# One transformer layer step: two attention branches, gated merge, and SwiGLU feed-forward

A Trainium2 kernel in Tile, and a series of changes to it. Each change is traced through the code, then its result is given.

The kernel runs 512 prompt tokens and 32 sample tokens through an index-selected attention branch and a second attention branch, a gated merge, an output projection and a feed-forward layer. Activations lie transposed in SBUF as `KD` = 8 columns of 128 features by `TOK` = 544 tokens, and the operands of the projection matmuls are split into a rounded part and a remainder so that three TensorE products carry the precision. `Weights`, `Pairs` and `DownPairs` stream weights by DMA into staging tiles and split them on ScalarE, GpSimd and VectorE, while Python generators interleave the attention streams. Head outputs, gates and branch products pass through DRAM tiles such as `o_d`, `gate_d` and `bprod_d`. Tile tracks every read and write and places the semaphores, tags with fixed `bufs` bound the slots, and `keep_in_program_order` pins chosen instructions.

## The inputs

The reference program's inputs, by name, type and shape:

~~~text
x_prompt: float32 [1, 512, 1024]
x_sample: float32 [8, 4, 1024]
cache_kv_a: float32 [1, 80, 128, 2, 2, 64]
cache_k_idx: float32 [1, 80, 128, 64]
cache_kv_b: float32 [1, 80, 128, 2, 8, 64]
page_table: int32 [8, 8]
w_in: float32 [1, 1024, 4936]
w_br_a: float32 [1, 512, 1024]
w_br_b: float32 [1, 512, 1024]
w_o: float32 [1, 1024, 1024]
norm_attn: float32 [1, 1024]
norm_ffn: float32 [1, 1024]
w_ffn_gate: float32 [1, 1024, 2816]
w_ffn_up: float32 [1, 1024, 2816]
w_ffn_down: float32 [1, 2816, 1024]
norm_final: float32 [1024]
~~~

## The kernel

This version passes the check below. Parts that the changes do not touch are left out, as marked.

~~~python
from contextlib import ExitStack
from itertools import cycle
import numpy as np
import concourse.bass as bass
import concourse.tile as tile
from concourse import mybir
from concourse.bass import ds
from concourse._compat import with_exitstack
F32 = mybir.dt.float32
F32R = mybir.dt.float32r
BF16 = mybir.dt.bfloat16
I32 = mybir.dt.int32
AF = mybir.ActivationFunctionType
OP = mybir.AluOpType
PSUM = bass.MemoryType.PSUM
P = 128
T = 512
NS = 32
TOK = T + NS
D = 1024
KD = D // P
NSEQ = 8
TS = 4
PAST = 1024
NPG = 8
DFF = 2816
KF = DFF // P
EPS = 1e-6
NEG = -1.0e30
BAN = -3.0e38
TAKEN = -3.3e38
NKEY = PAST + NS
CH = NKEY // 3
C_QA, C_KA, C_VA, C_QI, C_KI = 0, 512, 640, 768, 1280
C_QB, C_KB, C_VB, C_GA, C_GB = 1352, 1864, 2376, 2888, 3912
U8 = mybir.dt.uint8
F16 = mybir.dt.float16
NSEL = 256
def host_consts():
    pos = np.concatenate([np.arange(T), np.tile(PAST + np.arange(TS), NSEQ)]).astype(np.float32)
# ... lines 41 to 67 left out
class Weights:
    def __init__(self, nc, pool, ahead=1, stages=2):
        self.nc, self.pool, self.ahead, self.stages = nc, pool, ahead, stages
        self.extra = self.limit = self.low = None
        self.groups, self.tiles = [], []
        self.staged, self.ready = {}, {}
        self.next_stage = self.next_split = self.next_use = 0
    def add(self, parts, widths):
        g = len(self.groups)
        self.groups.append((parts, sum(widths), len(widths)))
        o = 0
        for w in widths:
            self.tiles.append((g, o, w))
            o += w
    def _stage(self, g):
        parts, width, _ = self.groups[g]
        nk = sum(a.shape[0] // P for a in parts)
        st = self.pool.tile([P, nk, width], F32, tag="wst", name="wst", bufs=self.stages)
        k = 0
        for a in parts:
            m = a.shape[0] // P
            self.nc.sync.dma_start(st[:, k:k + m, :], a.rearrange("(k p) c -> p k c", p=P))
            k += m
        self.staged[g] = st
    def _split(self, i):
        g, o, w = self.tiles[i]
        st = self.staged[g][:, :, o:o + w]
        nk = st.shape[1]
        pool, n = (self.extra[0], 1) if self.extra and self.extra[1](i) else (self.pool, 2)
        h = pool.tile([P, nk, w], F32R, tag="wh", name="wh", bufs=n)
        self.nc.scalar.activation(h, st, AF.Copy)
        l = pool.tile([P, nk, w], F32R, tag="wl", name="wl", bufs=n)
        if self.low is None:
            for k in (slice(0, nk // 2), slice(nk // 2, nk)):
                self.nc.gpsimd.tensor_sub(l[:, k], st[:, k], h[:, k].bitcast(F32))
        else:
            self.low.tensor_sub(l, st, h.bitcast(F32))
        self.ready[i] = (h, l)
    def prime(self, upto=None):
        while self.next_stage < min(len(self.groups), upto or self.stages):
            self._stage(self.next_stage)
            self.next_stage += 1
    def advance(self):
# ... lines 111 to 116 left out
        last = self.next_split == len(self.tiles) or self.tiles[self.next_split][0] != g
        if last and self.next_stage < (len(self.groups) if self.limit is None else self.tiles[self.limit][0]):
            self._stage(self.next_stage)
            self.next_stage += 1
    def take(self):
        i = self.next_use
        self.next_use += 1
        while self.next_split < (len(self.tiles) if self.limit is None else self.limit) and self.next_split <= i + self.ahead:
            self.advance()
        return self.ready.pop(i)
HN = TOK // 2
PLAIN = 16, 17
COLS = [f for f in range(KF) if f not in PLAIN]
DOWN = (0, 5), (5, 10)
KQ = (KF - DOWN[-1][-1]) // 2
class Pairs:
    FIRST = ("A11", "S1", "A12", "S2", "S3", "S4", "A22")
    REST = ("A11", "S2", "S1", "A12", "S3", "S4", "A22")
    STAGE = "S4"
    ON_POOL = "A12", "A22"
    def __init__(self, nc, pools, mats, pairs):
        self.nc, self.pools, self.mats = nc, pools, mats
        self.count = {}
        self.order = [(j, name) for j in range(pairs) for name in (self.REST if j else self.FIRST)]
        self.pairs = pairs
        self.raw, self.sums, self.ready = {}, {}, []
        self.staged = self.made = 0
        self.cuts = range(2)
    def _tile(self, tag, dt):
# ... lines 146 to 149 left out
        for (pool, _), b in zip(self.pools, bufs):
            if n < b:
                w = 4 * HN if pool is self.pools[0][0] else 8 * P
                t = pool.tile([P, w], dt, tag=tag, name=tag, bufs=b)
                return t[:, :8 * P].rearrange("p (g k c) -> p g k c", g=2, k=4)
# ... lines 155 to 184 left out
    def make(self):
# ... lines 186 to 198 left out
        if name in self.ON_POOL:
            for g in self.cuts:
                self.nc.gpsimd.tensor_sub(l[:, g], src[:, g], h[:, g].bitcast(F32))
        else:
            self.nc.vector.tensor_sub(l, src, h.bitcast(F32))
        self.ready.append((h, l))
    def take(self):
        while self.made < len(self.order) and len(self.ready) < 2:
            self.make()
            if self.order[self.made - 1][1] == self.STAGE and self.staged < self.pairs:
                self.stage()
        return self.ready.pop(0)
class DownPairs(Pairs):
    FIRST = Pairs.REST
    ON_POOL = "A11", "A12", "A22"
    def __init__(self, nc, pool, sums, places, w):
        super().__init__(nc, [(sums, {"ws": 3}), (pool, {"wst": 3, "wh": 2, "wl": 2})], w, KD // 2)
        self.places = places
        self.cuts = slice(0, KQ // 2), slice(KQ // 2, KQ)
    def _tile(self, tag, dt):
        n = self.count.get(tag, 0)
        self.count[tag] = n + 1
        if tag == "wst" and n % 6 < 3:
            return self.places[n % 6]
        pool, bufs = next((pool, b[tag]) for pool, b in self.pools if tag in b)
        return pool.tile([P, KQ, P], dt, tag=tag, name=tag, bufs=bufs)
    def stage(self):
        j = self.staged
        self.staged += 1
        for name in ("A11", "A21", "A22", "A12"):
            t = self._tile("wst", F32)
            c, k = (2 * j + int(name[1]) - 1) * P, (DOWN[-1][-1] + (int(name[2]) - 1) * KQ) * P
            self.nc.sync.dma_start(t, self.mats[k:k + KQ * P, c:c + P].rearrange("(k p) c -> p k c", p=P))
            self.raw[j, name] = t
def chain(gens):
    for g in gens:
        yield from g
K_COST = 0.34
S_COST = 200
H_COST = 65
D_COST = 174
TK_N = 80
LEAD = 2
W_LAT = 8
D_LAT = 6.0
G_LAT = 8.0
H_LAG = 2
KV_B = 6
KH_B = 4
NB = 8
@with_exitstack
def hybrid_step(ctx: ExitStack, tc: tile.TileContext, x_prompt, x_sample, cache_kv_a, cache_k_idx, cache_kv_b,
# ... lines 251 to 253 left out
    S = lambda t: t.bitcast(F32)
    def opened(name, bufs=1, **kw):
        st = ExitStack()
        return st.enter_context(tc.tile_pool(name=name, bufs=bufs, reuse_waits="tile", **kw)), st
    cpool = ctx.enter_context(tc.tile_pool(name="cpool", bufs=1))
    wpool = ctx.enter_context(tc.tile_pool(name="wpool", bufs=2))
    dram = ctx.enter_context(tc.tile_pool(name="dram", bufs=1, space=bass.MemoryType.DRAM))
    xk, xk_end = opened("xk", side="right")
    wk, wk_end = opened("wk", side="right")
    def log_exp():
        return nc.scalar.preload_act_table_set("natural_log_exp_and_others")
    log_exp()
    ident = cpool.tile([P, P], F32, name="ident")
    gains = cpool.tile([P, 2, KD], F32, name="gains")
# ... lines 268 to 270 left out
    x_sb = xp.tile([P, 5, D], F32, name="x_sb")
    def load_x(x, tiles):
        for i in tiles:
            eng = nc.scalar if i == 1 else nc.sync
            if i < 4:
                eng.dma_start(x[:, i, :], x_prompt[0, i * P:(i + 1) * P, :])
            else:
                eng.dma_start(x[:NS, i, :], x_sample.rearrange("n t d -> (n t) d"))
# ... lines 279 to 283 left out
    W = Weights(nc, wpool, stages=3)
    NG1 = 2
    GATES = [c0 + m * P for m in range(KD) for c0 in (C_GA, C_GB)]
# ... lines 287 to 314 left out
    cosT = rr.tile([P, 2, TOK], F32, name="cosT")
    nc.sync.dma_start(cosT.rearrange("p a b -> p (a b)"), c_rope)
    sinT, cosT = cosT[:, 1, :], cosT[:, 0, :]
    pt = cpool.tile([1, NSEQ * NPG], I32, name="pt")
    nc.sync.dma_start(pt, page_table.rearrange("(o a) b -> o (a b)", o=1))
    pg = cpool.tile([NPG, NSEQ], I32, name="pg")
# ... lines 321 to 324 left out
    masks = cpool.tile([P, 3 * P + 3 * NS + 1], F32, name="masks")
    nc.sync.dma_start(masks, c_masks[:, :3 * P + 3 * NS + 1])
    pgf = cpool.tile([NPG, NSEQ], F32, name="pgf")
# ... lines 328 to 330 left out
    cmb = xp.tile([P, 6 * P], F32, name="cmb")
    nc.sync.dma_start(cmb, c_masks[:, 3 * P + 3 * NS + 1:])
    mb = cpool.tile([P, 5 * P], BF16, name="mb")
    nc.vector.tensor_copy(mb, cmb[:, :5 * P])
    group = cpool.tile([P, P], F16, name="group")
# ... lines 336 to 338 left out
    identb = cpool.tile([P, P], BF16, name="identb")
    nc.gpsimd.tensor_copy(identb, ident)
    eps_t = cpool.tile([P, 1], F32, name="eps_t")
    nc.vector.memset(eps_t, EPS)
    ones = cpool.tile([P, P], F32, name="ones")
    nc.vector.memset(ones, 1.0)
    issued = []
    def page(dst, src, n, j, pat_):
        def go():
            r = nc.sync.value_load(pt[0:1, n * NPG + j:n * NPG + j + 1], min_val=0, max_val=src.shape[0] - 1)
            return nc.sync.dma_start(dst, src[ds(r, 1)].rearrange(pat_))
        if len(issued) >= 8:
            with tc.issue_after(issued[-8].ins):
                issued.append(go())
        else:
            issued.append(go())
    def gather(dst, src, n):
        nc.gpsimd.indirect_dma_start(out=dst, out_offset=None, in_=src,
                                     in_offset=bass.IndirectOffsetOnAxis(ap=rowid[:, n:n + 1], axis=0))
    V = {"wide": True, "banks": cycle([])}
    V["psum"], psum_end = opened("pmm", space=PSUM)
    def bank(tag, bufs):
        return V["psum"].tile([P, 512], F32, tag=tag, name=tag, bufs=bufs)
# ... lines 362 to 366 left out
    xh = xk.tile([P, KD, TOK], F32R, name="xh")
    xl = xk.tile([P, KD, TOK], F32R, name="xl")
    ms = cpool.tile([P, 5], F32, name="ms")
    rs = cpool.tile([P, 5], F32, name="rs")
# ... lines 371 to 374 left out
    def turned(x, f, k, ps):
        for o, i in enumerate(parts[f]):
            m = P if i < 4 else NS
            nc.tensor.transpose(ps[:, o * P:o * P + m], x[:m, i, k * P:(k + 1) * P], ident[:m, :m])
        return ps[:, :halves[f].stop - halves[f].start]
    def normed(i):
        m = P if i < 4 else NS
        sq = xp.tile([P, D], F32, tag="sq", name="sq", bufs=2)
# ... lines 383 to 390 left out
    def columns(f):
        hs = halves[f]
        for k in range(KD):
            px = turned(x_sb, f, k, next(px_banks)())
            nc.scalar.activation(xh[:, k, hs], px, AF.Copy, scale=gains[:, 0, k:k + 1])
            nc.vector.scalar_tensor_tensor(xl[:, k, hs], px, gains[:, 0, k:k + 1], S(xh[:, k, hs]), op0=OP.mult, op1=OP.subtract)
            yield
# ... lines 398 to 409 left out
    rowid = cpool.tile([P, NSEQ], I32, name="rowid")
    nc.vector.tensor_scalar(rowid, prow[:, :NSEQ], masks[:, 2 * P + 3 * NS:2 * P + 3 * NS + 1], None, op0=OP.add)
    xp_end.close()
    V["banks"], many = cycle([mm, zb, acc, acc]), cycle([mm, zb, acc, acc, lts, lts])
    def pieces(w, a, nk, m=P):
        (wh, wl), (ah, al) = w, a
        for f, hs in enumerate(halves):
# ... lines 417 to 422 left out
            yield hs, ps
    def product(w, a, nk, m=P):
        return (part for part in pieces(w, a, nk, m) if part)
    def place(b):
        return (t[:, 4 * (1 - b):4 * (2 - b), :] for t in (xh, xl))
# ... lines 428 to 438 left out
    def row(name, shape=(P, TOK), dt=F32):
        pool, bufs = V.get("rows", (rp if name == "y" else rr, (2, 2, 2, 1)))
        return pool.tile(list(shape), dt, tag="row" + name, name="row" + name, bufs=bufs["ywhl".index(name)])
    def scaled(scale=1.0):
        y = row("y")
        def use(hs, ps):
            nc.scalar.activation(y[:, hs], ps, AF.Copy, scale=scale)
        yield from proj(use)
        return y
    def rope(m=P, scale=1.0, also=None):
        y = row("y")
        def use(hs, ps):
            nc.scalar.activation(y[:m, hs], ps[:m], AF.Copy, scale=scale)
            if also is not None:
                also(hs, ps)
# ... lines 454 to 462 left out
    def split_act(y, m=P):
        h = row("h", (P, T), F32R)
        nc.vector.tensor_copy(h[:m], y[:m, :T])
        l = row("l", (P, T), F32R)
        nc.gpsimd.tensor_sub(l[:m], y[:m, :T], S(h[:m]))
        return h, l
    def token_major(y, m, prompt_dst, sample_dst):
# ... lines 470 to 476 left out
        sk = rr.tile([NS, P], F32, tag="sk", name="sk", bufs=2)
# ... lines 478 to 487 left out
    work_p = [wk.tile([P, (i + 1) * P], F32, name=f"work{i}") for i in range(1, 4)]
    mask_p = work_p
    score_s = wk.tile([NS, NKEY], F32, name="score_s")
    part = NKEY // 4
    score4 = wk.tile([P, part], F32, name="score4")
    ge4 = wk.tile([P, part], U8, name="ge4")
    tied_s = wk.tile([NS, NKEY], U8, name="tied_s")
    mask_s = wk.tile([NS, NKEY], BF16, name="mask_s")
    qsm = wk.tile([P, 4, NS], F32, name="qsm")
    knew = wk.tile([P, 2, 4, NS], F32R, name="knew")
    vnew = [wk.tile([NS, 4, P], F32R, name=f"vnew{v}") for v in range(2)]
    qad = wk.tile([P, 8, NS], F32, name="qad")
    nc.gpsimd.memset(qad, 0.0)
    kanew = [wk.tile([P, NS], F32R, name=f"kanew{v}") for v in range(2)]
    vanew = wk.tile([NS, 2, P], F32R, name="vanew")
    stacked = cpool.tile([64, NS], F32, name="stacked")
    nc.vector.tensor_add(stacked, ident[:64, :NS], ident[:64, NS:2 * NS])
    o_s = [wk.tile([P, 4, NS], F32, name=f"os{v}") for v in range(2)]
    o_d = [dram.tile([P, 4, T], F32, name=f"od{v}") for v in range(2)]
    q_d = dram.tile([4, 2, P, T], F32, name="q_d")
    qa_d = dram.tile([4, 2, P, T], F32, name="qa_d")
    k_d = dram.tile([8, 64, 2, T], F32, name="k_d")
    v_d = dram.tile([4, P, 4, 2, P], F32, name="v_d")
    ka_d = dram.tile([2, P, T], F32, name="ka_d")
    va_d = dram.tile([2, P, 4, P], F32, name="va_d")
    gate_d = dram.tile([P, 2 * KD, TOK], F32, name="gate_d")
    bprod_d = dram.tile([P, KD, TOK], F32, name="bprod_d")
    def rounds(w, m, count):
        for _ in range(count):
            m8 = cpool.tile([P, 8], F32, tag="m8", name="m8", bufs=4)
            nc.vector.max(out=m8[:m], in_=w)
            nc.vector.match_replace(out=w, in_to_replace=m8[:m], in_values=w, imm_value=TAKEN)
            yield 0
    def topk_sample():
        for g in range(4):
            nc.sync.dma_start(score4[g * NS:(g + 1) * NS, :], score_s[:, g * part:(g + 1) * part])
        cand = cpool.tile([P, 1], I32, tag="cand", name="cand", bufs=3)
        nc.gpsimd.memset(cand, 0)
        for bit in range(31, -1, -1):
            cnt = cpool.tile([P, 1], F16, tag="cnt", name="cnt", bufs=2)
# ... lines 528 to 532 left out
            new = cpool.tile([P, 1], I32, tag="cand", name="cand", bufs=3)
# ... lines 534 to 542 left out
        more = cpool.tile([NS, 2], F32, name="more")
# ... lines 544 to 553 left out
    def topk_prompt():
        for i in (1, 2, 3):
            yield from rounds(work_p[i - 1], P, 16)
            nc.vector.tensor_scalar(mask_p[i - 1], work_p[i - 1], -3.2e38, -NEG, op0=OP.is_gt, op1=OP.mult)
# ... lines 558 to 561 left out
    wi_d = dram.tile([8, NS], F32, name="wi_d")
# ... lines 563 to 575 left out
        def index_weights(hs, ps):
            nc.vector.tensor_scalar(wiT[:, hs], ps[64:72], float(8 ** -0.5 * 64 ** -0.5), None, op0=OP.mult)
# ... lines 578 to 593 left out
    def dense_qb():
        for j in range(4):
            y = yield from scaled(0.125)
            nc.vector.tensor_copy(qsm[:, j, :], y[:, T:TOK])
            for v, t in enumerate(split_act(y)):
                nc.sync.dma_start(q_d[j, v], S(t))
            yield 0.1
# ... lines 601 to 609 left out
    def dense_vb():
        for j in range(4):
# ... lines 612 to 616 left out
            vs = hp.tile([P, 4, 2, P], F32R, tag="vs", name="vs", bufs=2)
# ... lines 618 to 654 left out
    def dense_gates(which):
        for i in which:
            y = yield from scaled()
            nc.sync.dma_start(gate_d[:, i, :], y)
            yield 0.1
    def idx_gather(n):
        V["kraw", n] = raw = V["ip"].tile([P, 4, P], F32, tag="kraw", name="kraw", bufs=2)
        gather(raw.rearrange("p s d -> p (s d)"), kidx, n)
    def idx_keys(n):
# ... lines 664 to 667 left out
        kt = ip.tile([P, 4, P], F32, tag="kti", name="kti", bufs=2)
# ... lines 669 to 677 left out
    def idx_sample():
        ip = V["ip"]
        qs, qbi, kinew, khh, kll, wiT, wtok, wrow = V["idx"]
        sTi = ip.tile([P, NPG + 1, NS], F32, name="sTi")
        for p in range(4):
            sp = lat()
            rl = ip.tile([P, 2, NPG, 8, TS], F32, tag="rli", name="rli", bufs=2)
# ... lines 685 to 702 left out
        rl = ip.tile([P, 2, NPG, 8, TS], F32, tag="rli", name="rlin", bufs=2)[:NS, 0]
# ... lines 704 to 732 left out
    def weights_out(src, i, pt):
        tp = lat()
        for k in range(i + 1):
            nc.tensor.transpose(tp[:, k * P:(k + 1) * P], src[:, k * P:(k + 1) * P], ident)
        tpv = tp.rearrange("p (k t) -> p k t", k=4)[:, :i + 1, :]
        hi, lo = (t[:, :i + 1, i % 2, :] for t in pt)
        nc.scalar.activation(hi, tpv, AF.Copy)
        nc.vector.tensor_sub(lo, tpv, S(hi))
    def values_out(pool, stat, half, pt, dst, e, direct=None):
# ... lines 742 to 749 left out
        tmp = pool.tile([P, 2 * P], F32, tag="tmp", name="tmp", bufs=2)
# ... lines 751 to 759 left out
    def staged(heads, scores, weights, values):
        units = [(hd, i) for hd in heads for i in range(4)]
        out = {}
        for k in range(len(units) + H_LAG + 1):
# ... lines 764 to 770 left out
            if u > 0 and units[u - 1][1] % 2:
                values(*units[u - 1])
                yield 0.4 + 0.2 * units[u - 1][1]
    def twice(dst, src):
        for r in (slice(0, 64), slice(64, P)):
            nc.sync.dma_start(dst[r], src)
    def two_parts(dst, src, e):
        for v, r in enumerate((slice(0, 64), slice(64, P))):
            nc.sync.dma_start(dst[r], src[v, e * 64:e * 64 + 64, :])
    def sb_load(hd):
        hp = V["hp"]
        j = hd // 2
        q = hp.tile([P, T], F32R, tag="qq", name="qq", bufs=2)
        kk = hp.tile([P, 2, T], F32R, tag="kk", name="kk", bufs=2)
# ... lines 785 to 787 left out
        if hd % 2 == 0:
            V["v", j] = hp.tile([P, 4, 2, P], F32R, tag="vs", name="vs", bufs=2)
            nc.sync.dma_start(S(V["v", j]), v_d[j])
    def sb_first(hd, i):
# ... lines 792 to 804 left out
        b = hp.tile([P, T], F32, tag="b", name="b", bufs=H_LAG + 1)
        if "g" not in V:
            V["g"] = cycle([hp.tile([P, T + 1], F32, name=f"g{k}") for k in range(2)])
# ... lines 808 to 816 left out
    def sb_second(hd, i, b):
        hp = V["hp"]
        if i % 2 == 0:
            V["sbp", i // 2] = [hp.tile([P, i + 2, 2, P], F32R, tag=f"pt{i}", name="pt", bufs=2) for _ in range(2)]
        weights_out(b, i, V["sbp", i // 2])
    def sb_third(hd, i):
        vs = V["v", hd // 2]
        values_out(V["hp"], lambda k: vs[:, k, hd % 2, :], i // 2, V["sbp", i // 2], o_d[1][:, hd // 2, :], hd % 2)
    def dsa_load(hd):
        q = V["dp"].tile([P, T], F32R, tag="qq", name="qqa", bufs=2)
        two_parts(S(q), qa_d[hd // 2], hd % 2)
        V["dsaq", hd] = q
    def dsa_first(hd, i):
# ... lines 830 to 839 left out
        sm = dp.tile([P, T], F32, tag="sm", name="sm", bufs=H_LAG + 1)
        mx = dp.tile([P, 3], F32, tag="mx", name="mx", bufs=6)
# ... lines 842 to 847 left out
    def dsa_second(hd, i, sm):
        dp = V["dp"]
        if i % 2 == 0:
            V["dsap", i // 2] = [dp.tile([P, i + 2, 2, P], F32R, tag=f"pt{i}", name="pt", bufs=2) for _ in range(2)]
        weights_out(sm, i, V["dsap", i // 2])
    placed = {}
    def dsa_third(hd, i):
        if hd % 2 == 0 and i == 1 and "free" in V:
            placed[hd // 2] = [t[:, hd // 2, :] for t in place(0)]
        direct = placed.get(hd // 2)
        va = V["kv_a"][1]
        c, e = hd // 4, hd % 2
        values_out(V["dp"], lambda k: va[:, k, c, e * 64:e * 64 + 128], i // 2, V["dsap", i // 2], o_d[0][:, hd // 2, :], e, direct)
    def sum_parts(pool, dst, ps, n, most=None):
        t = pool.tile([64, 2 * P + NS], F32, tag="half", name="half", bufs=2)
        nc.scalar.activation(t[:, :n], ps[64:, :n], AF.Copy)
        if most is None:
            nc.vector.tensor_add(dst, ps[:64, :n], t[:, :n])
        else:
            nc.vector.tensor_tensor_reduce(dst, ps[:64, :n], t[:, :n], 1.0, BAN, OP.add, OP.max, most)
    rows = {}
    def sb_sample():
        sp_ = V["sp"]
        qb = sp_.tile([P, 1160], F32R, name="qb")
        nc.gpsimd.memset(S(qb), 0.0)
        def keys(p, c, b, jj):
            if jj == 0:
                V["kp"] = []
                for pg in (2 * c, 2 * c + 1):
                    raw = V["kv"].tile([P, 512], F32, tag="kv", name="kb", bufs=KV_B)
# ... lines 878 to 885 left out
            kk = sp_.tile([P, 2, 2, 2 * P + NS], F32R, tag="kk", name="kk", bufs=KH_B)
# ... lines 887 to 891 left out
        def queries(p):
            for e in range(2):
                r = slice(e * 64, e * 64 + 64)
                src = qsm[r, :, p * 8:(p + 1) * 8].rearrange("p j (n t) -> p n j t", n=2)
                hi, lo = (qb[r, c + e * 4:c + e * 4 + 1088].rearrange("p (n j c) -> p n j c", n=2, j=4)[:, :, :, :TS]
                          for c in (0, 64))
                nc.vector.tensor_copy(hi, src)
                nc.vector.tensor_sub(lo, src, S(hi))
# ... lines 900 to 927 left out
        def weights(g, zr):
            nc.vector.tensor_add(zr[:, PAST:], zr[:, PAST:], sbnew[:, g, :])
            r = sp_.tile([P, NKEY], F32, tag="sg", name="sbg", bufs=1)
# ... lines 931 to 936 left out
            a2 = sp_.tile([P, NPG + 1, 4, 2, NS], F32R, tag="a2", name="a2", bufs=1)
# ... lines 938 to 952 left out
        def values(g):
            a2 = V["a2"]
            before = None
            for n4 in range(4):
                n = 4 * g + n4
                o = acc()
                for pg in range(NPG + 1):
                    if pg < NPG:
                        raw = V["kv"].tile([P, 512], F32, tag="kv", name="vb", bufs=KV_B)
                        page(raw, kvb[:, :, 1], n, pg, "o s h d -> s (o h d)")
                        vv = sp_.tile([P, 2, 512], F32R, tag="kk", name="vv2", bufs=KH_B)
# ... lines 964 to 976 left out
                ot = sp_.tile([64, 512], F32, tag="sg", name="ot", bufs=1)
# ... lines 978 to 992 left out
        for g in range(2):
            zr = sp_.tile([P, NKEY], F32, tag="zr", name="zr", bufs=1)
# ... lines 995 to 997 left out
    def keys_values(pool, p):
        raws = [pool.tile([P, NPG, 2, P], F32, tag="kav", name="kav", bufs=2) for _ in range(2)]
        for b in range(2):
            gather(raws[b].rearrange("p s c d -> p (s c d)"), kva, 2 * p + b)
        return raws
    def dsa_sample():
        dp = V["ds"]
        stat = []
        for v in range(2):
            t = dp.tile([P, 2, P], F32R, name=f"qap{v}")
            nc.gpsimd.memset(S(t), 0.0)
            stat.append(t)
        def keys(c, raws):
# ... lines 1011 to 1015 left out
            kh = dp.tile([P, 2, 2 * P + NS], F32R, tag="kah", name="kah", bufs=2)
            kl = dp.tile([P, 2, 2 * P + NS], F32R, tag="kal", name="kal", bufs=2)
# ... lines 1018 to 1031 left out
        def scores(p, raws):
# ... lines 1033 to 1039 left out
            sr = dp.tile([64, NKEY], F32, tag="sr", name="sr", bufs=2)
            mx = dp.tile([64, 8], F32, tag="mxs", name="mxs", bufs=2)
# ... lines 1042 to 1054 left out
        def value_parts(raw, j0):
            t = dp.tile([P, 4, 2, P], F32R, tag="va2", name="va2", bufs=3)
            src = raw[:, j0:j0 + 4, 1, :]
            nc.scalar.activation(t[:, :, 0, :], src, AF.Copy)
            nc.gpsimd.tensor_sub(t[:, :, 1, :], src, S(t[:, :, 0, :]))
            return t
        def values(p, raws):
            sr = V["sr", p]
            pT = dp.tile([P, NPG + 1, 2, 2, NS], F32R, tag="pT", name="pT", bufs=1)
# ... lines 1064 to 1085 left out
            ot = dp.tile([64, 4 * P], F32, tag="oa", name="oa", bufs=1)
# ... lines 1087 to 1094 left out
            for c in range(2):
                for e in range(2):
                    dst = o_s[0][e * 64:e * 64 + 64, 2 * c:2 * c + 2, p * 8:(p + 1) * 8]
                    nc.vector.tensor_copy(dst.rearrange("p j (n t) -> p j n t", n=2),
                                          ov[c * 64:c * 64 + 64, 4 * c + e:4 * c + 4:2])
        raws = V["raws"]
# ... lines 1101 to 1109 left out
    def steps(gen, budget):
        while budget > 0:
            c = next(gen, None)
            if c is None:
                return False
            budget -= c
        return True
# ... lines 1117 to 1119 left out
    V["rows"] = ip, (3, 2, 2, 2)
    W.extra, W.ahead = (ip, lambda i: i % 3 == 1), 2
    V["idx"] = (ip.tile([P, 8, T], F32R, name="qs"), ip.tile([P, 8, 2, 8, TS], F32, name="qbi"),
                ip.tile([P, NS], F32, name="kinew"), ip.tile([P, T], F32R, name="khh"), ip.tile([P, T], F32R, name="kll"),
                ip.tile([8, TOK], F32, name="wiT"), ip.tile([P, 4, 8], F32, name="wtok"), ip.tile([P, 8, NS], F32, name="wrow"))
    nc.gpsimd.memset(V["idx"][1], 0.0)
    for k, _ in enumerate(dense_idx()):
        if k in (20, 37):
            idx_gather(k // 20)
        if k == 60:
            W.ahead = 1
    W.extra = None
    del V["rows"]
    for _ in chain([idx_prompt(), idx_sample()]):
# ... lines 1134 to 1142 left out
    V["wide"] = False
    def heads_load(b, j):
        h, l = place(b)
        nc.sync.dma_start(S(l[:, j, :T]), o_d[b][:, j, :])
    def heads_out(b, j):
        h, l = place(b)
        nc.scalar.activation(h[:, j, :T], S(l[:, j, :T]), AF.Copy)
        (nc.vector if j % 2 else nc.gpsimd).tensor_sub(l[:, j, :T], S(l[:, j, :T]), S(h[:, j, :T]))
    def samples_out(b):
        h, l = place(b)
        nc.scalar.activation(h[:, :, T:], o_s[b], AF.Copy)
        nc.vector.tensor_sub(l[:, :, T:], o_s[b], S(h[:, :, T:]))
    def branch_product(b):
        return product(W.take(), place(b), 4)
    def branch_b():
        while not (V.get("sb_heads") and V.get("sb_samples")):
            yield 0.3
        for j in range(4):
            heads_load(1, j)
        V["free"] = True
        samples_out(1)
        yield 2.0
        for j in range(4):
            heads_out(1, j)
            yield 0.5
        for m in range(NB):
            y = row("y")
            for hs, ps in branch_product(1):
                nc.scalar.activation(y[:, hs], ps, AF.Copy)
                yield 1.4
            nc.sync.dma_start(bprod_d[:, m, :], y)
    def samples():
        V["sp"], end = opened("sbs", side="right")
# ... lines 1176 to 1195 left out
    def dsa_keys(dp):
        kaa, va = dp.tile([P, 2, 2, T], F32R, name="kaa"), dp.tile([P, 4, 2, 192], F32R, name="va")
        twice(S(kaa).rearrange("p v c t -> p (v c) t"), ka_d.rearrange("v (c d) t -> d (v c) t", c=2))
        for v, places in enumerate(((0, 2), (1,))):
            vv = dp.tile([P, 4, P], F32R, tag="vv", name="vv", bufs=1)
            nc.sync.dma_start(S(vv), va_d[v])
            for o in places:
                nc.gpsimd.tensor_copy(va[:, :, :, o * 64:o * 64 + 64], vv.rearrange("p i (c d) -> p i c d", c=2))
        return kaa, va
    def beside(streams, also):
        streams = [[g, total, 0.0] for g, total in streams]
        while streams:
            st = min(streams, key=lambda x: x[2] / x[1])
            also(st[2] / st[1])
            c = next(st[0], None)
            if c is None:
                streams.remove(st)
            else:
                st[2] += c
    done = [0]
    def topk_share(share):
        while done[0] < TK_N * share:
            next(topk, None)
            done[0] += 1
# ... lines 1220 to 1222 left out
    for j in range(4):
        if j not in placed:
            heads_load(0, j)
    samples_out(0)
    for j in range(4):
        if j not in placed:
            heads_out(0, j)
# ... lines 1230 to 1234 left out
    hT = late.tile([P, KD, TOK], F32, name="hT")
    def tiles_of(pool, tag, fs):
        t = pool.tile([P, len(fs), TOK], F32, tag=tag, name="act", bufs=1)
        act.update({f: t[:, k] for k, f in enumerate(fs)})
        return t
# ... lines 1240 to 1242 left out
    hg2 = [hp.tile([P, 4, TOK], F32, tag=f"hg{n}", name="hg", bufs=1) for n in range(2)]
    hg = lambda m: hg2[m // 4][:, m % 4]
    rst2 = hp.tile([P, TOK], F32, tag="rst2", name="rst2", bufs=1)
    xu, xu_end = opened("xu")
    gates = [xu.tile([P, KD, TOK], F32, tag=f"u{v}", name="gates", bufs=1) for v in "hl"]
    gates = [t[:, k] for t in gates for k in range(KD)]
    ep, ep_end = opened("ep")
    mh = ep.tile([P, KD, TOK], F32R, name="mh")
    ml = ep.tile([P, KD, TOK], F32R, name="ml")
    gp, gp_end = opened("gp")
    W.extra, W.ahead = (gp, lambda i: i % 3 == 1 and i < ffn - KD - 4), 2
    for m in range(NB):
        for f in range(2 * m, min(2 * m + 2, KD)):
            tc.keep_in_program_order(nc.sync.dma_start(gates[f], gate_d[:, f, :]))
        tc.keep_in_program_order(nc.sync.dma_start(hT[:, m, :], bprod_d[:, m, :]))
    def gate(m, b):
        t = gates[2 * m + b]
        nc.scalar.activation(t, t, AF.Sigmoid)
        return t
    for m in range(NB, KD):
        for n, (hs, ps) in enumerate(branch_product(1)):
            if n:
                nc.vector.tensor_copy(hT[:, m, hs], ps)
            else:
                nc.scalar.activation(hT[:, m, hs], ps, AF.Copy)
    for m in range(KD):
        t, g = gate(m, 0), gate(m, 1)
        nc.gpsimd.tensor_mul(hT[:, m, :], g, hT[:, m, :])
        for hs, ps in branch_product(0):
            nc.vector.tensor_mul(ps, ps, t[:, hs])
            nc.vector.tensor_add(ps, ps, hT[:, m, hs])
            nc.scalar.activation(mh[:, m, hs], ps, AF.Copy)
            nc.vector.tensor_sub(ml[:, m, hs], ps, S(mh[:, m, hs]))
        for f in range(KD + 4 * m, min(KD + 4 * m + 4, 2 * KD)):
            tc.keep_in_program_order(nc.sync.dma_start(gates[f], gate_d[:, f, :]))
    W.extra, W.ahead = None, 1
    gp_end.close()
    xk_end.close()
    uh, ul = (xu.tile([P, KD, TOK], F32R, tag=f"u{v}", name=f"u{v}", bufs=1) for v in "hl")
    fw, fw_end = opened("fw", side="right")
    B = Pairs(nc, [(fw, {"wst": 3, "wh": 1, "wl": 1, "ws": 3}), (wpool, {"wst": 3, "wh": 2, "wl": 2})], (w_gate[0], w_up[0]),
              len(COLS) // 2)
    xe_pool, xe_end = opened("xe")
    sqa = xe_pool.tile([P, TOK], F32, name="sqa")
    for m in range(KD):
        sq = sqa if m == 0 else xe_pool.tile([P, TOK], F32, tag="sq", name="sq2", bufs=2)
        xe = xe_pool.tile([P, 5, P], F32, tag="xe", name="xe", bufs=2)
        cc = slice(m * P, (m + 1) * P)
        nc.sync.dma_start(xe[:, :4, :], x_prompt[0].rearrange("(i p) c -> p i c", p=P)[:, :, cc])
        nc.sync.dma_start(xe[:NS, 4, :], x_sample.rearrange("n t d -> (n t) d")[:, cc])
        xt = [turned(xe, f, 0, lat()) for f in range(2)]
        for f, (hs, ps) in enumerate(product(W.take(), (mh, ml), KD)):
            h = hT[:, m, hs]
            nc.vector.tensor_copy(h, xt[f])
            nc.vector.tensor_add(h, ps, h)
# ... lines 1298 to 1301 left out
        if m < KD - 1:
            nc.scalar.activation(uh[:, m], hg(m), AF.Copy)
            nc.vector.tensor_sub(ul[:, m], hg(m), S(uh[:, m]))
        nc.scalar.activation(sq, hT[:, m, :], AF.Square, scale=1.0 / 32)
        if 0 < m < KD - 1:
            nc.vector.tensor_add(sqa, sqa, sq)
        if m == KD - 3:
            B.stage()
            tc.keep_in_program_order(log_exp())
    hv = [slice(0, HN), slice(HN, TOK)]
    def normed_gate(ps, hs):
        w = hs.stop - hs.start
        t = tp2.tile([P, w], F32, tag=f"gn{w}", name="gn", bufs=1)
        nc.vector.tensor_mul(t, ps, rst2[:, hs])
        nc.scalar.activation(t, t, AF.Silu)
        return t
# ... lines 1318 to 1327 left out
    t1 = tp2.tile([P, 4, HN], F32, name="t1")
    xs, xs_end = opened("xs", side="right")
    XOPS = ("B11", "T2", "T1", "B21", "T3", "B22", "T4")
    xop = {n: [xs.tile([P, 4, HN], F32R, tag=f"x{n}{v}", name=f"x{n}{v}", bufs=1) for v in "hl"] for n in XOPS}
    def block(name):
        return hg2[int(name[1]) - 1][:, :, hv[int(name[2]) - 1]]
    def normed_block(name):
        r = rst2[:, hv[int(name[2]) - 1]]
        nc.vector.tensor_mul(block(name), block(name), r[:, None, :].to_broadcast([P, 4, HN]))
    def x_parts(name, src, eng=nc.vector, late=False):
        h, l = xop[name]
        first = nc.scalar.activation(h, src, AF.Copy)
        if late:
            tc.keep_in_program_order(first)
        for k in (slice(0, 2), slice(2, 4)):
            eng.tensor_sub(l[:, k], src[:, k], S(h[:, k]))
    def first_pair():
        for f in PLAIN:
            gates = [normed_gate(ps, hs) for hs, ps in (first if f == PLAIN[0] else product(W.take(), (uh, ul), KD))]
            yield
            for t, (hs, ps) in zip(gates, product(W.take(), (uh, ul), KD)):
                nc.vector.tensor_mul(act[f][:, hs], ps, rst2[:, hs])
                nc.vector.tensor_mul(act[f][:, hs], act[f][:, hs], t)
            yield
# ... lines 1352 to 1379 left out
    for f in range(10):
        act[f] = fp.tile([P, TOK], F32, name=f"act{f}")
    PRODUCTS = {"A11": ("A", "B11"), "S2": ("B", "T2"), "S1": ("C", "T1"), "A12": ("A", "B21"), "S3": ("B", "T3"),
                "S4": ("C", "B22"), "A22": ("B", "T4")}
    def two(tag):
        return fp.tile([P, 2, HN], F32, tag=tag, name=tag, bufs=1)
    parts2 = []
    def act_parts(upto):
        places = [f"x{n}{v}" for n in XOPS for v in "hl"]
        while len(parts2) < upto:
            f = len(parts2)
            t = xs.tile([P, 2, TOK], F32R, tag=places[f % 14], name="actp", bufs=1)
            nc.scalar.activation(t[:, 0], act[f], AF.Copy)
            nc.vector.tensor_sub(t[:, 1], act[f], S(t[:, 0]))
            parts2.append((t[:, 0], t[:, 1]))
    def swiglu(f, half, both):
        nc.scalar.activation(both[:, 0], both[:, 0], AF.Silu)
        nc.vector.tensor_mul(act[f][:, hv[half]], both[:, 0], both[:, 1])
    for j in range(len(COLS) // 2):
        banks2, kept = {}, {}
        fs = COLS[2 * j:2 * j + 2]
        for name in Pairs.REST if j else Pairs.FIRST:
            b, xn = PRODUCTS[name]
            first = b not in banks2
            if first:
                banks2[b] = V["psum"].tile([P, 2, 512], F32, tag=b, name=f"ff{b}", bufs=1)
            ps = banks2[b][:, :, :HN]
            wh, wl = B.take()
            if j == len(COLS) // 2 - 1 and name == "A22":
                W.limit = None
                W.prime(W.next_stage + 3)
                W.advance()
# ... lines 1412 to 1425 left out
            elif name == "S1":
                kept["P15"] = two("p15")
                nc.vector.tensor_add(kept["P15"], ps, kept["P1"])
                if j == 0:
                    tc.keep_in_program_order(nc.vector.tensor_sub(t4, block("B21"), t2))
                    x_parts("T4", t4, late=True)
                    held["hg0"] = tiles_of(hp, "hg0", range(12, 16))
                    held["hg1"] = tiles_of(hp, "hg1", range(18, 22))
            elif name == "A12":
                gs = fp.tile([P, HN], F32, tag="gs", name="gs", bufs=1)
# ... lines 1436 to 1441 left out
            if j == len(COLS) // 2 - 1:
                act_parts(min(DOWN[-1][-1], len(parts2) + 2))
    psum_end.close()
    V["psum"], psum_end = opened("pdn", space=PSUM)
# ... lines 1446 to 1448 left out
    def blocks(name):
        return [t[:, :, hv[int(name[2]) - 1]] for t in f32[int(name[1]) - 1]]
    def four(n):
        if n < 8:
            return fw.tile([P, 4, HN], F32R, tag=("wst", "ws", "wh", "wl")[(n // 3, n - 4)[n > 6]], name="x4", bufs=3 if n < 6 else 1)
        return xs.tile([P, 4, HN], F32R, tag=("xB22h", "xB22l", "xT4h", "xT4l")[n - 8], name="x4", bufs=1)
    dop = {}
    def d_parts(name, src):
        n = 2 * len(dop)
        if name == "T4":
            two_, four_ = fa.tile([P, 2, 2, HN], F32R, tag="e1", name="x2", bufs=1), hp.tile([P, 2, 4, HN], F32R, tag="hg0", name="x4", bufs=1)
            dop[name] = [(two_[:, v], four_[:, v]) for v in range(2)]
        else:
            dop[name] = [(dn.tile([P, 2, HN], F32R, name=f"x2{n + v}"), four(n + v)) for v in range(2)]
        for h, l, x in zip(*dop[name], src):
            tc.keep_in_program_order(nc.scalar.activation(h, x, AF.Copy))
            nc.vector.tensor_sub(l, x, S(h))
    def d_sum(dst, a, b):
        dst, a, b = blocks(dst), blocks(a), blocks(b)
        for o, x, y in zip(dst, a, b):
            nc.vector.tensor_sub(o, x, y)
        return dst
    def operands():
        d_parts("B11", blocks("B11"))
        yield
        d_parts("T1", d_sum("B11", "B12", "B11"))
        yield
        d_parts("B22", blocks("B22"))
        yield
        d_parts("T3", d_sum("B12", "B22", "B12"))
        yield
        d_parts("T2", d_sum("B22", "B22", "B11"))
        yield
        d_parts("B21", blocks("B21"))
        yield
        d_parts("T4", d_sum("B21", "B21", "B22"))
        yield
    def down(ps, w, ks, hs):
        wh, wl = w
        for k in range(*ks):
            ah, al = parts2[k]
            for p, (ww, aa) in enumerate(((wh, ah), (wl, ah), (wh, al))):
                nc.tensor.matmul(ps, ww[:, k - ks[0], :], aa[:, hs], start=(k + p == 0), stop=(k + 1 == DOWN[-1][-1] and p == 2))
    tc.keep_in_program_order(log_exp())
    W.low = nc.vector
    todo = operands()
    for m in range(KD):
# ... lines 1496 to 1500 left out
        for f, hs in enumerate(halves):
            nc.vector.tensor_add(hT[:, m, hs], pss[f], hT[:, m, hs])
        for _ in range(2 if m == 3 else 1):
            next(todo, None)
        if m == KD - 3:
            e = hp.tile([P, 2, KQ, P], F32, tag="hg1", name="raw", bufs=1)
            places = [e[:, 0], e[:, 1], late.tile([P, KQ, P], F32, tag="e2", name="raw", bufs=1)]
            Q = DownPairs(nc, wpool, dn, places, w_down[0])
# ... lines 1509 to 1512 left out
    kept = lambda shape: xs.tile(shape, F32, tag=next(spot), name="y", bufs=1)
# ... lines 1514 to 1517 left out
    sums = hp.tile([P, TOK], F32, tag="rst2", name="sums", bufs=1)
    ssm = sums[:, :5 * KD].rearrange("p (i m) -> p i m", i=5)
    ss2 = sums[:, 5 * KD:5 * KD + 5]
    newton = sums[:, 5 * KD + 5:5 * KD + 15].rearrange("p (a i) -> p a i", a=2)
    nc.gpsimd.memset(ssm, 1.0)
    turn = cycle(range(2))
    rows = lambda i: P if i < 4 else NS
    def rows_of(m, f, ps, tiles, last=False):
        h = hT[:, m, :]
        nc.vector.tensor_add(h[:, hv[f]], ps, h[:, hv[f]])
        tp = lat()
        for a, i in enumerate(tiles):
            nc.tensor.transpose(tp[:rows(i), a * P:(a + 1) * P], h[:, i * P:i * P + rows(i)], ident)
        tpv = tp.rearrange("p (a b) -> p a b", a=4)
        cc = slice(m * P, (m + 1) * P)
        sq = sq3[:, next(turn)]
        for a, i in enumerate(tiles):
            n = rows(i)
            nc.scalar.activation(sq[:n, a, :], tpv[:n, a, :], AF.Square, scale=1.0 / 32, accum_out=ssm[:n, i, m:m + 1])
        if not last:
            for a, i in enumerate(tiles):
                nc.vector.tensor_mul(yt[i][:rows(i), cc], tpv[:rows(i), a, :], gb[:rows(i), cc])
# ... lines 1540 to 1549 left out
    def rows_done(i, eng, tp=None):
        n = rows(i)
        y_, s_ = yt[i], ss2[:n, i:i + 1]
        done, cl = slice(0, D if tp is None else D - P), slice(D - P, D)
        if tp is not None:
            nc.vector.scalar_tensor_tensor(y_[:n, cl], tp[:n], s_, gb[:n, cl], op0=OP.mult, op1=OP.mult)
        if eng is nc.scalar:
            nc.scalar.activation(y_[:n, done], y_[:n, done], AF.Copy, scale=s_)
        else:
            nc.vector.tensor_scalar(y_[:n, done], y_[:n, done], s_, None, op0=OP.mult)
        out = y_p[0, i * P:(i + 1) * P, :] if i < 4 else y_s.rearrange("n t d -> (n t) d")
        (eng if eng is nc.scalar else nc.sync).dma_start(out, y_[:n])
    for j in range(KD // 2):
        banks2 = {}
        m0, m1 = 2 * j, 2 * j + 1
        for name in Q.REST:
            b, xn = PRODUCTS[name]
            first = b not in banks2
            if first:
                banks2[b] = V["psum"].tile([P, 512], F32, tag=b, name=f"dn{b}", bufs=2)
# ... lines 1570 to 1576 left out
            if name == "A11":
                nc.vector.tensor_add(hT[:, m0:m0 + 2, hv[1]], ps[:, None, :].to_broadcast([P, 2, HN]), hT[:, m0:m0 + 2, hv[1]])
                nc.vector.tensor_add(hT[:, m1, hv[0]], ps, hT[:, m1, hv[0]])
            elif name == "S2":
                nc.vector.tensor_add(hT[:, m0, hv[1]], ps, hT[:, m0, hv[1]])
            elif name == "S1":
                nc.vector.tensor_add(hT[:, m1, hv[1]], ps, hT[:, m1, hv[1]])
            elif name == "A12":
                rows_of(m0, 0, ps, (0, 1))
            elif name == "S3":
                rows_of(m1, 1, ps, (3, 4))
            elif name == "S4":
                rows_of(m0, 1, ps, (2, 3, 4))
                if m1 == KD - 1:
                    scales(slice(3, 5))
            else:
                tpv = rows_of(m1, 0, ps, (0, 1, 2), m1 == KD - 1)
    scales(slice(0, 3))
    for i, eng in ((0, nc.vector), (1, nc.scalar), (2, nc.vector), (3, nc.scalar), (4, nc.vector)):
        rows_done(i, eng, tpv[:, i] if i < 3 else None)
# ... lines 1597 to 1603 left out
_INS = ["x_prompt", "x_sample", "cache_kv_a", "cache_k_idx", "cache_kv_b", "page_table", "w_in", "w_br_a", "w_br_b",
        "w_o", "norm_attn", "norm_ffn", "w_ffn_gate", "w_ffn_up", "w_ffn_down", "norm_final"]
_OUTS = [(1, 512, 1024), (8, 4, 1024), (1, 1, 512, 2, 2, 64), (1, 1, 512, 64), (1, 1, 512, 2, 8, 64),
         (1, 8, 4, 2, 2, 64), (1, 8, 4, 64), (1, 8, 4, 2, 8, 64)]
def kernel(**inputs):
# ... lines 1609 to 1612 left out
    for name in _INS:
        a = np.ascontiguousarray(inputs[name])
        arrays[f"in_{name}"] = a
        args.append(nc.dram_tensor(f"in_{name}", a.shape, mybir.dt.from_np(a.dtype), kind="ExternalInput").ap())
    for i, c in enumerate(host_consts()):
        arrays[f"in_const_{i}"] = c
        args.append(nc.dram_tensor(f"in_const_{i}", c.shape, F32, kind="ExternalInput").ap())
    for i, shape in enumerate(_OUTS):
        args.append(nc.dram_tensor(f"out_{i}", shape, F32, kind="ExternalOutput").ap())
# ... lines 1622 to 1626 left out
~~~

## The check

Each version is built for the chip and then run in the instruction-level simulator with its race detector on. The run must end, and the outputs must be finite and agree with the reference within bounds. A version can fail by a data race (a PSUM bank conflict among them), a semaphore race, a deadlock, NaN or inf, wrong values, a read of memory that it has not written, or a refusal by the build. The simulator fills memory that was never written with NaN and refuses most reads of bytes that still belong to an earlier tile. Tile gives a tile its slot at its first write; tiles of one tag take their slots in the order in which the code first writes them, while other ready work may be reordered; a deadlock over slots is found when the kernel is built.

## Change 1, to the kernel above

~~~diff
--- before.py
+++ after.py
@@ -1158,13 +1158,10 @@
         while not (V.get("sb_heads") and V.get("sb_samples")):
             yield 0.3
         for j in range(4):
-            heads_load(1, j)
+            heads_out(1, j)
+        samples_out(1)
         V["free"] = True
-        samples_out(1)
-        yield 2.0
-        for j in range(4):
-            heads_out(1, j)
-            yield 0.5
+        yield 3.0
         for m in range(NB):
             y = row("y")
             for hs, ps in branch_product(1):
@@ -1222,11 +1219,8 @@
         pass
     for j in range(4):
         if j not in placed:
-            heads_load(0, j)
+            heads_out(0, j)
     samples_out(0)
-    for j in range(4):
-        if j not in placed:
-            heads_out(0, j)
     V["kr_end"].close()
     rp_end.close()
     wk_end.close()
~~~

The change removes the `heads_load` calls for both branches, calls `heads_out` in their place, and sets `V["free"]` after `samples_out(1)`. Two things are to be checked: whether `l[:, j, :T]` holds the head outputs kept in `o_d` when `heads_out` reads it, and whether `V["free"]` is set only once `dsa_third` may write into `place(0)`.

`heads_out(b, j)` copies `S(l[:, j, :T])` into `h` and then subtracts `h` from `l`, so `h` and `l` together represent whatever `l` held before. `sb_third` gives `values_out` the destination `o_d[1][:, hd // 2, :]` and no `direct`. The printed line that returns those heads to SBUF is `nc.sync.dma_start(S(l[:, j, :T]), o_d[b][:, j, :])` in `heads_load`, which no printed line calls any more. `place(1)` is columns 0 to 3 of `xh` and `xl`, and `columns` had filled `xl` with the rounding remainder of the normalised input. Those bytes are written and finite, but they are not heads. Branch 0 does the same in columns 4 to 7 for each `j` not in `placed`.

Between the end of the `while` and `V["free"] = True` no `yield` stands, in either order, and `beside` advances one generator at a time. `dsa_third` therefore sees the flag at the same point.

`samples_out` still fills `[:, :, T:]` from `o_s`. Sample rows stay right, while the prompt rows multiply input remainders by the branch weights and come out finite and wrong.

Verdict: it gives wrong values.

Result: the version gave wrong values.

~~~text
output 0 (1, 512, 1024): relative error 1.170e+00 (under 2e-2 is asked for); farthest at (0, 151, 632): -20.259065628051758 for 14.334949493408203
output 1 (8, 4, 1024): relative error 2.712e-06 (under 2e-2 is asked for); farthest at (4, 1, 16): -0.36644303798675537 for -0.36631932854652405
output 2 (1, 1, 512, 2, 2, 64): relative error 3.968e-07 (under 2e-2 is asked for); farthest at (0, 0, 315, 0, 0, 54): -25.512969970703125 for -25.512950897216797
output 3 (1, 1, 512, 64): relative error 3.952e-07 (under 2e-2 is asked for); farthest at (0, 0, 41, 41): -15.490086555480957 for -15.490099906921387
output 4 (1, 1, 512, 2, 8, 64): relative error 3.958e-07 (under 2e-2 is asked for); farthest at (0, 0, 102, 1, 6, 32): 20.667144775390625 for 20.667163848876953
[cut]
~~~

## Change 2, to the kernel above

~~~diff
--- before.py
+++ after.py
@@ -1252,9 +1252,9 @@
     gp, gp_end = opened("gp")
     W.extra, W.ahead = (gp, lambda i: i % 3 == 1 and i < ffn - KD - 4), 2
     for m in range(NB):
-        for f in range(2 * m, min(2 * m + 2, KD)):
-            tc.keep_in_program_order(nc.sync.dma_start(gates[f], gate_d[:, f, :]))
-        tc.keep_in_program_order(nc.sync.dma_start(hT[:, m, :], bprod_d[:, m, :]))
+        nc.sync.dma_start(hT[:, m, :], bprod_d[:, m, :])
+    for f in range(KD):
+        nc.sync.dma_start(gates[f], gate_d[:, f, :])
     def gate(m, b):
         t = gates[2 * m + b]
         nc.scalar.activation(t, t, AF.Sigmoid)
~~~

The change issues all `hT` loads from `bprod_d` first and then the first `KD` `gates` loads, without `keep_in_program_order` on either. Two things are to be checked: whether the unpinned DMAs obtain the slots of `hT` and `gates` without a cycle against other `nc.sync` work, and whether each `gates` entry and `hT` column is loaded before the Sigmoid or multiply that reads it.

`hT` is one tile, first written, in the order of the code, by the load of column 0. `gates` lies in two tiles, tags `uh` and `ul`, each with `bufs=1` and each the first of its tag in `xu`; entries 0 to 7 are in the first and 8 to 15 in the second. The loads read `gate_d` and `bprod_d`, stored by earlier phases, so they wait for no data from the merge loop. Besides the pinned loads of the later `gates` entries, the `nc.sync` work there is `_stage`, which uses `wst` of `wpool`, a different tag. Staging can wait on merge progress through `wh` and the banks, but the loads do not wait on staging for data or for a slot, so these waits run one way.

`range(NB)` loads all eight `hT` columns and `range(KD)` loads `gates` 0 to 7. The pinned loop adds 8 to 11 at `m` = 0 and 12 to 15 at `m` = 1. `gate(m, b)` reads entry `2 * m + b`, so entry 8 is first needed at `m` = 4. Every Sigmoid and `tensor_mul` has its own load earlier in the program, and Tile makes it wait for that load's completion, whatever order the unpinned DMAs finish in.

Verdict: it passes the check.

Result: the version passed the check.

## Change 3, on top of change 2

~~~diff
--- before.py
+++ after.py
@@ -1251,10 +1251,11 @@
     ml = ep.tile([P, KD, TOK], F32R, name="ml")
     gp, gp_end = opened("gp")
     W.extra, W.ahead = (gp, lambda i: i % 3 == 1 and i < ffn - KD - 4), 2
-    for m in range(NB):
-        nc.sync.dma_start(hT[:, m, :], bprod_d[:, m, :])
-    for f in range(KD):
-        nc.sync.dma_start(gates[f], gate_d[:, f, :])
+    def merge_loads(m):
+        return [nc.sync.dma_start(dst, src[:, k, :]) for dst, src, k in
+                ((gates[2 * m], gate_d, 2 * m), (gates[2 * m + 1], gate_d, 2 * m + 1), (hT[:, m, :], bprod_d, m))]
+    for m in range(KD // 2):
+        merge_loads(m)
     def gate(m, b):
         t = gates[2 * m + b]
         nc.scalar.activation(t, t, AF.Sigmoid)
~~~

The change replaces the two up-front load loops with `merge_loads`, called for the first `KD // 2` columns, each call loading two `gates` entries and one `hT` column. Two things are to be checked: whether each of the sixteen `gates` entries is loaded before its Sigmoid, and whether `hT[:, m, :]` holds its `bprod_d` column for every `m` that `nc.gpsimd.tensor_mul` reads.

`merge_loads` runs for `m` = 0 to 3 and loads `gates[2 * m]` and `gates[2 * m + 1]`, which are entries 0 to 7. The pinned loop is unchanged from the version it starts from: `range(KD + 4 * m, min(KD + 4 * m + 4, 2 * KD))` gives 8 to 11 at `m` = 0 and 12 to 15 at `m` = 1. All sixteen entries are loaded before `gate(m, b)` reads them.

The same four calls load `hT` columns 0 to 3, where `range(NB)` had loaded eight. The loop `for m in range(NB, KD)` is `range(8, 8)` and writes none, and the `tensor_copy(h, xt[f])` into `hT` comes after the merge. Columns 4 to 7 have no writer before the multiply that reads them.

`hT` received its slot with the first of these loads. Iterations 0 to 3 find their data. At `m` = 4, `nc.gpsimd.tensor_mul(hT[:, m, :], g, hT[:, m, :])` has no load to wait for and reads bytes of `hT` that still belong to an earlier tile in that memory. The simulator refuses the read; a chip would multiply stale data.

Verdict: it reads memory that it has not written, or goes out of bounds.

Result: the version read memory that it had not written, or went out of bounds.

~~~text
RuntimeError: Attempt to read data for sbuf tensor hT_8915 (id: 1065) accessed memory that's potentially conflicting with
  - kav_7423 (line 999, id: 880)
~~~
